# A change to a kernel

A Trainium2 kernel in Tile. Each change is traced through the code before it is run; then its result is given, and at the end why.

## The inputs

From the reference program:

~~~python
D_MODEL = 1024
BATCH = 1
SEQ = 256
DEPTH = 2
DEC_BATCH = 1
DEC_SEQ = 256
PAST_LEN = 128
HY_WIDTH = D_MODEL // 2
HY_ORDER = 2
FILT_EMB = 33
FILT_BANDS = (FILT_EMB - 1) // 2
FILT_HIDDEN = 64
DECAY_TARGET = 1e-2
FAST_DECAY_PCT = 0.3
SLOW_DECAY_PCT = 1.5
N_DIR = 2
HEAD_DIM = 64
N_Q_HEADS = (D_MODEL // 2) // HEAD_DIM
N_KV_HEADS = 2
GQA_GROUP = N_Q_HEADS // N_KV_HEADS
WINDOW = 128
BLOCK = 128
ROPE_THETA = 10000.0
ATTN_WIDTH = N_Q_HEADS * HEAD_DIM
KV_WIDTH = N_KV_HEADS * HEAD_DIM
HY_COLS = (HY_ORDER + 1) * HY_WIDTH
IN_COLS = HY_COLS + ATTN_WIDTH + 2 * KV_WIDTH + 2 * D_MODEL
SPLITS = (HY_COLS, HY_COLS + ATTN_WIDTH, HY_COLS + ATTN_WIDTH + KV_WIDTH,
          HY_COLS + ATTN_WIDTH + 2 * KV_WIDTH, HY_COLS + ATTN_WIDTH + 2 * KV_WIDTH + D_MODEL)
PEER_HEADS = 8
N_KEYS = 128
N_EXPERTS = N_KEYS * N_KEYS
PEER_TOPK = 16
PEER_QDIM = 256
PEER_HALF = PEER_QDIM // 2
PEER_CHUNK = 128
EPS = 1e-6
kernel_name = "hybrid_hyena_swa_peer_encoder"
~~~

The reference program's inputs, by name, type and shape:

~~~text
x_prompt: float32 [1, 256, 1024]
x_sample: float32 [1, 256, 1024]
c_prompt: float32 [1, 1024]
c_sample: float32 [1, 1024]
w_mod: float32 [2, 1024, 6144]
b_mod: float32 [2, 6144]
g_norm1: float32 [2, 1024]
g_norm2: float32 [2, 1024]
w_in: float32 [2, 1024, 4352]
conv_w: float32 [2, 3, 1536]
conv_b: float32 [2, 1536]
f_w1: float32 [2, 33, 64]
f_b1: float32 [2, 64]
f_freq: float32 [2, 64]
f_w2: float32 [2, 64, 64]
f_b2: float32 [2, 64]
f_w3: float32 [2, 64, 2048]
f_bias: float32 [2, 2, 512]
q_gain: float32 [2, 64]
k_gain: float32 [2, 64]
sink: float32 [2, 8]
w_pa: float32 [2, 512, 1024]
w_pb: float32 [2, 512, 1024]
w_out: float32 [2, 1024, 1024]
peer_wq: float32 [2, 1024, 2048]
peer_k1: float32 [2, 128, 128]
peer_k2: float32 [2, 128, 128]
peer_u: float32 [2, 16384, 1024]
peer_v: float32 [2, 16384, 1024]
~~~

## The kernel

This version passes the check below. Parts that the changes do not touch are left out, as marked.

~~~python
import math
from contextlib import ExitStack
import numpy as np
import concourse.bass as bass
import concourse.tile as tile
from concourse import mybir
from concourse._compat import with_exitstack
import concourse._compat as _compat
def _warn_once_fixed(msg, *args, **kwargs):
    pass
_compat.warn_once_per_call_stack = _warn_once_fixed
_compat.log.warn_once_per_call_stack = _warn_once_fixed
# ... lines 13 to 15 left out
RIGHT = 'right'
F16 = mybir.dt.float16
U32 = mybir.dt.uint32
AF = mybir.ActivationFunctionType
OP = mybir.AluOpType
# ... lines 21 to 23 left out
L = 2
T = 512
TS = 256
NT = 4
TD = 384
ND = TD // 16
VG = 8
# ... lines 31 to 37 stand in the diff
HYW = 512
NH = 8
TOPK = 16
# ... lines 41 to 50 left out
(C_BMOD, C_G1, C_G2, C_CW, C_CB, C_FB, C_QG, C_KG, C_FB1, C_FF, C_FB2, C_SINK, N_COLS) = (
    0, 48, 56, 64, 100, 112, 120, 121, 122, 123, 124, 125, 133)
@with_exitstack
def trunk(ctx, tc, xT, cT, c_rows, w_mod0, w_modT, cols, w_in, f_w1, f_w2, f_w3, w_pab, w_out, w_q, k12, u_tab, v_tab, u_rows,
          c_mat, c_zt, c_dec, c_dft, c_idft, c_rope, c_mask, yT):
    nc = tc.nc
    E = ctx.enter_context
    pers = E(tc.tile_pool(name="pers", bufs=1))
    wp = E(tc.tile_pool(name="wp", bufs=2))
# ... lines 60 to 70 stand in the diff
        gates_ = [[(w_in, l, 19 + 2 * i, N_IN), (w_in, l, 20 + 2 * i, N_IN)] for i in range(KD)]
        for i in range(4):
            order += gates_[i]
        for i in range(KD):
            order += [(w_pab, l, i, KD)] + (gates_[i + 4] if i + 4 < KD else [])
# ... lines 76 to 82 stand in the diff
    def load_next():
        src, l, i, n = order[st["load"]]
        r = wp.tile([128, 1024], F32, name="wraw", bufs=LOADS + 1)
        raw[st["load"]] = r
# ... lines 87 to 90 left out
        src, l, i, n = order[j]
# ... lines 92 to 98 left out
    def weight(src, l, i):
        j = st["use"]
        assert order[j][0].tensor.name == src.tensor.name and order[j][1:3] == (l, i), (order[j], i)
        while st["prep"] < min(len(order), j + PREPS + 1):
            prep_next()
        st["use"] += 1
        return ready.pop(j)
    def mm3(out, a, b, first, last):
        nc.tensor.matmul(out, lhsT=a[0], rhs=b[1], start=first, stop=False)
        nc.tensor.matmul(out, lhsT=a[0], rhs=b[0], start=False, stop=False)
        nc.tensor.matmul(out, lhsT=a[1], rhs=b[0], start=False, stop=last)
    def mm3_chunk(out, w, rhs, k0=0, k1=KD, n=T):
        for k in range(k0, k1):
            mm3(out, (w[0][:, k * 128:(k + 1) * 128], w[1][:, k * 128:(k + 1) * 128]),
                (rhs[0][:, k - k0, :n], rhs[1][:, k - k0, :n]), k == k0, k == k1 - 1)
# ... lines 114 to 116 left out
        nc.vector.tensor_scalar(m, src, scale, EPS, op0=OP.mult, op1=OP.add)
# ... lines 118 to 124 left out
    def run_all(gen):
        for _ in gen:
            pass
    def pull(gen, budget):
        while gen is not None and budget > 0:
            c = next(gen, None)
            if c is None:
                return None
# ... lines 133 to 152 stand in the diff
    gain = [pers.tile([128, 2, KD, 2], F32, name=f"gain{l}") for l in range(L)]
# ... lines 154 to 201 stand in the diff
        k = pool.tile([64, TS], F32, name="sk")
        nc.vector.tensor_scalar(k, a, INV2PI, MAGIC, op0=OP.mult, op1=OP.add)
        nc.vector.tensor_scalar(k, k, -MAGIC, None, op0=OP.add)
        for c in (PI2_A, PI2_B, PI2_C):
# ... lines 206 to 264 stand in the diff
                nc.vector.tensor_copy(ssum[:, t:t + 1], pt[t][:, 0:1])
            r = np_.tile([128, NT], F32, name="r")
            rsqrt(np_, r, ssum, 1.0 / D, "r")
            rb = bank([128, T], "rb")
            for t in range(NT):
# ... lines 270 to 300 stand in the diff
                return p
            def conv(i):
                p = proj(7 + i).rearrange("p (s t) -> p s t", s=2)
                o = hy[:, i, :].rearrange("p (s t) -> p s t", s=2)
                cw = [col[l][:, C_CW + 12 * j + i:C_CW + 12 * j + i + 1] for j in range(3)]
                nc.scalar.activation(o, p, AF.Identity, bias=col[l][:, C_CB + i:C_CB + i + 1], scale=cw[1])
                nc.vector.scalar_tensor_tensor(o[:, :, 1:], p[:, :, :TS - 1], cw[0], o[:, :, 1:],
# ... lines 308 to 324 stand in the diff
                for j in range(2):
                    p = proj(19 + 2 * i + j)
# ... lines 327 to 340 stand in the diff
                for i in range(4):
                    split(yaH[:, i, :], yaL[:, i, :], hy[:, i, :])
                for i in range(KD):
                    w = weight(w_pab, l, i)
                    sg = sgs.pop(i)
                    for j, y in ((1, (ybH, ybL)), (0, (yaH, yaL))):
                        p = bank([128, T], "pab")
                        mm3_chunk(p, w, y, 4 * j, 4 * j + 4)
                        nc.vector.tensor_mul(sg[j], sg[j], p)
# ... lines 350 to 364 stand in the diff
            if a < b:
                nc.vector.scalar_tensor_tensor(x[:, i, a:b], p[:, a - t0:b - t0], modc[l][:, at + i, s:s + 1],
                                               x[:, i, a:b], op0=OP.mult, op1=OP.add)
    def attention(l, ap, proj, yb):
# ... lines 369 to 375 left out
        pss = bank([128, NT, 6, 2], "qss")
        for n, i in enumerate((4, 5, 0, 1, 2, 3)):
            p = proj(n)
            sq = ap.tile([128, T], F32, name="qsq", bufs=2)
            nc.scalar.activation(sq, p, AF.Square)
# ... lines 381 to 387 stand in the diff
        nc.scalar.copy(vT, p)
        r = ap.tile([128, NT, 6, 2], F32, name="rq")
        rsqrt(ap, r, pss, 1.0 / 64, "rq")
# ... lines 391 to 402 left out
            rs = ap.tile([128, 2, TS], F32, name="rs", bufs=2)
# ... lines 404 to 432 left out
            es = ap.tile([128, NH], F32, name="es", bufs=2)
# ... lines 434 to 458 left out
                pt = ap.tile([128, 2, 2, 128], F32, name="pt", bufs=2)
# ... lines 460 to 467 left out
        for t in range(NT):
            if t + 1 < NT:
                S[t + 1] = soft(t + 1)
# ... lines 471 to 482 stand in the diff
                for c in range(4):
                    nc.tensor.transpose(p[:, c, :], hy[:, c, s * TS + t * 128:s * TS + (t + 1) * 128], ident)
                nc.scalar.copy(u[:, t, :], p.rearrange("p c n -> p (c n)"))
# ... lines 486 to 503 left out
        def inverse(o, s, Y):
            tc_ = slice(s * TS, (s + 1) * TS)
            for c in range(0, 4, 2):
# ... lines 507 to 513 left out
                for i in range(2):
                    fb = col[l][:, C_FB + 4 * o + c + i:C_FB + 4 * o + c + i + 1]
                    nc.vector.scalar_tensor_tensor(cy[:, i, :], hy[:, c + i, tc_], fb, p[:, i, :],
# ... lines 517 to 525 stand in the diff
            Y = []
            for s in range(2):
                Y.append(next(g[s]))
# ... lines 529 to 532 left out
    def top16(src, scr, v, ix):
        nc.vector.max(out=v[:, 0:8], in_=src)
        nc.vector.match_replace(out=scr, in_to_replace=v[:, 0:8], in_values=src, imm_value=NEG_TOP)
# ... lines 536 to 543 stand in the diff
                p = bank([128, NT, 128], "sc")
                for t in range(NT):
                    nc.tensor.matmul(p[:, t, :], lhsT=q[:, t * 128:(t + 1) * 128], rhs=kk[:, j, :],
                                     start=True, stop=True)
                s = qp.tile([128, NT, 128], F32, name="sc", bufs=3)
                nc.scalar.copy(s, p)
                for t in range(NT):
                    scr = qp.tile([128, 128], F32, name="scr", bufs=2)
                    top16(s[:, t, :], scr, val[:, t, j, h, :], ixu[:, t, j, h, :])
            last = None
            for h in range(NH):
                for j in range(2):
                    p = bank([128, T], "q")
                    mm3_chunk(p, weight(w_q, l, 2 * h + j), (hH, hL))
                    q = qp.tile([128, T], F32, name="qT", bufs=2)
                    nc.scalar.copy(q, p)
# ... lines 560 to 565 stand in the diff
        HB = 4
        shp = [128, HB, TOPK, TOPK]
        io16 = iota[:, None, None, 0:TOPK].to_broadcast(shp)
# ... lines 569 to 573 left out
        for at, i0, i1, n in CAND:
# ... lines 575 to 606 left out
                oh = rp.tile(shp, F32, name="oh")
# ... lines 608 to 619 left out
    def route_tiles(l, rp, rb, val, ixu, tiles):
        for t in range(TD // 128):
            while len(tiles) > 1:
                yield 1.0
            eg = rp.tile([128, 3, NH, TOPK], F32, name="eg", bufs=1)
            yield from route(rp, val, ixu, t, eg)
            p = bank([128, 3, 128], "egT")
# ... lines 627 to 651 stand in the diff
            nc.scalar.activation(stg[b][:, :, g * 4:g * 4 + 4].rearrange("p e t -> p t e"), p, AF.Copy,
                                 scale=1.0 / GSCALE)
            if g == 3:
                nc.scalar.dma_start(g_d[l][t * 8 + b], stg.pop(b))
# ... lines 656 to 683 stand in the diff
    def gathered(l, gp, rp, val, ixu, hrow, yrow):
        eg = gp.tile([128, 3, NH, TOPK], F32, name="egl")
        yield from route(rp, val, ixu, NT - 1, eg)
# ... lines 687 to 691 left out
        a = gp.tile([128, 128], F32, name="ga")
        rows = {}
        seq = [(tab, j) for tab in (u_rows, v_rows) for j in range(128)]
        AHEAD = 3
        def fetch(i):
            tab, j = seq[i]
            r = gp.tile([128, D], F32, name="row", bufs=AHEAD + 1)
            nc.gpsimd.indirect_dma_start(out=r[:, :], out_offset=None, in_=tab[:, :],
                                         in_offset=bass.IndirectOffsetOnAxis(ap=idx[:, j:j + 1], axis=0))
            rows[i] = r
        for i in range(AHEAD):
            fetch(i)
        for i, (tab, j) in enumerate(seq):
# ... lines 705 to 712 left out
                    nc.vector.tensor_mul(a[:, c], a[:, c], ef[:, 2, c])
            elif j == 0:
                nc.vector.tensor_scalar(yrow, r, a[:, 0:1], None, op0=OP.mult)
# ... lines 716 to 821 stand in the diff
        nc.sync.dma_start(yT[:, k:k + 2, :], x[:, k:k + 2, :])
def _constants():
    f32 = np.float32
    p = np.arange(128)
    ident = np.eye(128)
    rot = np.zeros((128, 128))
    for m in range(128):
        if m % 64 < 32:
            rot[m + 32, m] = -1.0
        else:
# ... lines 832 to 838 stand in the diff
    ang = (bands * w).astype(f32).astype(np.float64)
    zt = np.zeros((64, TS), f32)
# ... lines 841 to 849 stand in the diff
    dft = np.concatenate([np.cos(th), np.sin(th)], axis=1)
    dft = dft.reshape(2, 128, 512).transpose(1, 0, 2).astype(f32)
    wf = np.where(k == 0, 1.0, 2.0)[:, None] / n
    idft = np.concatenate([np.cos(th) * wf, np.sin(th) * wf], axis=0)
    idft = idft.reshape(4, 128, TS).transpose(1, 0, 2).astype(f32)
    inv = (10000.0 ** (-np.arange(0, 64, 2) / 64.0)).astype(f32)
    ra = (np.arange(TS, dtype=f32)[:, None] * inv[None, :]).astype(f32).astype(np.float64)
# ... lines 857 to 859 left out
    return dict(c_mat=mats, c_zt=zt, c_dec=dec, c_dft=dft, c_idft=idft, c_rope=rope, c_mask=mask)
def _chunks(w):
    l, k, n = w.shape
    return w.reshape(l, k // 128, 128, n // 128, 128).transpose(0, 3, 2, 1, 4).reshape(l, n // 128, 128, k)
def _arrays(a):
    a = {k: np.asarray(v) for k, v in a.items()}
    out = {}
    x = np.concatenate([a["x_prompt"][0], a["x_sample"][0]], axis=0)
    out["xT"] = x.T.reshape(KD, 128, T).transpose(1, 0, 2)
# ... lines 869 to 875 stand in the diff
        w = w.reshape(L, -1, 128)
        cols[:, :, at:at + w.shape[1]] = w.transpose(0, 2, 1)
    put(C_BMOD, a["b_mod"])
# ... lines 879 to 885 left out
    for at, n in ((C_FB1, "f_b1"), (C_FF, "f_freq"), (C_FB2, "f_b2")):
# ... lines 887 to 890 left out
    hy, q, k, v, ga, gb = np.split(w, [1536, 2048, 2176, 2304, 3328], axis=2)
# ... lines 892 to 923 left out
~~~

## The check

Each version is built for the chip and then run in the instruction-level simulator with its race detector on. The run must end, and the outputs must be finite and agree with the reference within bounds. A version can fail by a data race, a semaphore race, a deadlock, NaN or inf, wrong values, a read of memory that it has not written, or a refusal by the build. The simulator fills memory that was never written with NaN and refuses most reads of bytes that still belong to an earlier tile. Tile gives a tile its slot at its first write; tiles of one tag take their slots in the order in which the code first writes them, while other ready work may be reordered; a deadlock over slots is found when the kernel is built.

## Change 1, to the kernel above

~~~diff
--- before.py
+++ after.py
@@ -31,7 +31,9 @@
 NC = 64
 CAND = ((0, 0, 1, 16), (16, 1, 4, 8), (40, 4, 8, 4), (56, 8, 16, 1))
 GSCALE = 32768.0
-GU = 160
+GU = 128
+R0 = 104
+GEND = 101
 GT_RATE = 2.0
 D = 1024
 KD = 8
@@ -60,11 +62,14 @@
     ps = E(tc.tile_pool(name="ps", bufs=8, space=PSUM))
     dp = E(tc.tile_pool(name="dp", bufs=1, space=DRAM))
     v_rows = v_tab.rearrange("l c p n -> (l c p) n")
+    def pool(**kw):
+        return tc.tile_pool(reuse_waits="tile", **kw)
     def bank(shape, name="b"):
         return ps.tile(shape, F32, name=name, tag="b")
     def split(h, lo, src):
         nc.scalar.copy(h, src)
         return nc.vector.tensor_sub(lo, src, h.bitcast(F32))
+    V_ORDER = list(range(R0, 128)) + list(range(R0))
     order = []
     for l in range(L):
         order += [(w_in, l, i, N_IN) for i in range(19)]
@@ -76,7 +81,7 @@
         order += [(w_out, l, i, KD) for i in range(KD)]
         order += [(w_q, l, i, 16) for i in range(16)]
         order += [(u_tab, l, i, 128) for i in range(128)]
-        order += [(v_tab, l, i, 128) for i in range(128)]
+        order += [(v_tab, l, i, 128) for i in V_ORDER]
     st = dict(load=0, prep=0, use=0)
     raw, ready = {}, {}
     LOADS, PREPS = 3, 2
@@ -133,20 +138,12 @@
             budget -= c
         return gen
     x = pers.tile([128, KD, T], F32, name="x")
-    col = []
-    for l in range(L):
-        t = pers.tile([128, N_COLS], F32, name=f"col{l}")
-        nc.sync.dma_start(t, cols[l])
-        col.append(t)
-    for k in range(0, KD, 2):
-        nc.sync.dma_start(x[:, k:k + 2, :], xT[:, k:k + 2, :])
-    mats = pers.tile([128, 5, 128], F32, name="mats")
-    nc.sync.dma_start(mats, c_mat)
-    ident, rotm, blk, iota, ones = (mats[:, i, :] for i in range(5))
+    col = [pers.tile([128, N_COLS], F32, name=f"col{l}") for l in range(L)]
+    mats = pers.tile([128, 388], F32, name="mats")
+    nc.sync.dma_start(col[0], cols[0])
+    ident, rotm, iota = (mats[:, i * 128:(i + 1) * 128] for i in range(3))
+    halves, ones = mats[:, 384:386], mats[:, 386:388]
     iota2 = pers.tile([128, 128, 2], F16, name="iota2")
-    nc.vector.tensor_copy(iota2, iota[:, :, None].to_broadcast([128, 128, 2]))
-    iota16 = pers.tile([128, 128], F16, name="iota16")
-    nc.vector.tensor_copy(iota16, iota)
     hH = pers.tile([128, KD, T], F32R, name="hH")
     hL = pers.tile([128, KD, T], F32R, name="hL")
     modc = [pers.tile([128, 48, 2], F32, name=f"modc{l}") for l in range(L)]
@@ -154,48 +151,38 @@
     flt_d = [[dp.tile([128, 4, HYW], F32, name=f"flt_d{l}{o}") for o in range(2)] for l in range(L)]
     a_d = [dp.tile([128 // VG, 128, VG, TD], F32, name=f"a_d{l}") for l in range(L)]
     g_d = [dp.tile([ND, 128, 128, 16], F32, name=f"g_d{l}") for l in range(L)]
-    def mod_finish(l, part, src):
-        lo, hi = ((0, 16), (16, 48))[part]
-        nc.vector.tensor_add(modc[l][:, lo:hi, :], src,
-                             col[l][:, C_BMOD + lo:C_BMOD + hi, None].to_broadcast([128, hi - lo, 2]))
-        sc0, g0 = ((8, C_G1), (32, C_G2))[part]
-        nc.vector.scalar_tensor_tensor(gain[l][:, part], modc[l][:, sc0:sc0 + 8, :], 1.0,
-                                       col[l][:, g0:g0 + 8, None].to_broadcast([128, 8, 2]),
-                                       op0=OP.add, op1=OP.mult)
-    def modulation_first():
-        with tc.tile_pool(name="m0", bufs=1) as mp:
-            ct = mp.tile([128, KD, 2], F32, name="ct")
-            nc.sync.dma_start(ct, cT)
-            sct = mp.tile([128, KD, 2], F32, name="sct")
-            nc.scalar.activation(sct, ct, AF.Silu)
-            p = bank([128, 16, 2], "mod")
-            for j in list(range(8, 16)) + list(range(8)):
-                w = mp.tile([128, 1024], F32, name="mraw", bufs=8)
-                nc.sync.dma_start(w, w_mod0[j])
-                for k in range(KD):
-                    nc.tensor.matmul(p[:, j, :], lhsT=w[:, k * 128:(k + 1) * 128], rhs=sct[:, k, :],
-                                     start=k == 0, stop=k == KD - 1)
-            mod_finish(0, 0, p)
-    def modulation(l, part, mp, cb):
-        lo, hi = ((0, 16), (16, 48))[part]
-        acc = mp.tile([128, hi - lo, 2], F32, name=f"macc{part}")
+    def mod_finish(l, lo, hi):
+        m = modc[l][:, lo:hi, :]
+        nc.vector.tensor_add(m, m, col[l][:, C_BMOD + lo:C_BMOD + hi, None].to_broadcast([128, hi - lo, 2]))
+        for part, (sc0, g0) in enumerate(((8, C_G1), (32, C_G2))):
+            if lo <= sc0 < hi:
+                nc.vector.scalar_tensor_tensor(gain[l][:, part], modc[l][:, sc0:sc0 + 8, :], 1.0,
+                                               col[l][:, g0:g0 + 8, None].to_broadcast([128, 8, 2]),
+                                               op0=OP.add, op1=OP.mult)
+    def modulation(todo, mp, cb, bufs):
         ws = {}
-        def fetch(j):
-            if j < hi:
-                w = mp.tile([128, 1024], F32, name="mraw", bufs=3)
-                nc.sync.dma_start(w, w_modT[l, j])
-                ws[j] = w
-        fetch(lo)
-        fetch(lo + 1)
-        for j in range(lo, hi):
-            fetch(j + 2)
-            w = ws.pop(j)
+        def fetch(n):
+            if n < len(todo):
+                w = mp.tile([128, 1024], F32, name="mraw", bufs=bufs)
+                nc.sync.dma_start(w, w_modT[todo[n][0], todo[n][1]])
+                ws[n] = w
+        for n in range(bufs - 1):
+            fetch(n)
+        for n, (l, j) in enumerate(todo):
+            fetch(n + bufs - 1)
+            w = ws.pop(n)
             for s in range(2):
                 junk = mp.tile([128, 1024], BF16, name="junk")
                 nc.vector.scalar_tensor_tensor(junk, w, 1.0, cb[:, s, :], op0=OP.mult, op1=OP.mult,
-                                               accum_out=acc[:, j - lo, s:s + 1])
+                                               accum_out=modc[l][:, j, s:s + 1])
+            if j % 8 == 7:
+                mod_finish(l, j - 7, j + 1)
             yield 1
-        mod_finish(l, part, acc)
+    def load_cb(pool):
+        cb = pool.tile([128, 2, D], F32, name="cb")
+        nc.sync.dma_start(cb, c_rows[None].to_broadcast([128, 2, D]))
+        nc.scalar.activation(cb, cb, AF.Silu)
+        return cb
     def sine(pool, out, p, b, f):
         a = pool.tile([64, TS], F32, name="sa")
         nc.vector.tensor_scalar(a, p, b, f, op0=OP.add, op1=OP.mult)
@@ -206,59 +193,68 @@
             nc.vector.scalar_tensor_tensor(a, k, -c, a, op0=OP.mult, op1=OP.add)
         nc.vector.tensor_scalar(a, a, PI_LO, -PI_LO, op0=OP.min, op1=OP.max)
         nc.scalar.activation(out, a, AF.Sin)
-    def filters(l):
-        with tc.tile_pool(name=f"flt{l}", bufs=1) as fp:
-            zt = fp.tile([64, TS], F32, name="zt")
-            nc.sync.dma_start(zt, c_zt)
-            w12 = fp.tile([64, 2, 64], F32, name="w12")
-            nc.sync.dma_start(w12[:, 0, :], f_w1[l])
-            nc.sync.dma_start(w12[:, 1, :], f_w2[l])
-            w3 = fp.tile([64, 4, HYW], F32, name="w3")
-            nc.sync.dma_start(w3, f_w3[l].rearrange("k (j n) -> k j n", j=4))
-            dec = fp.tile([128, 2, 2, HYW], F32, name="dec")
-            nc.sync.dma_start(dec, c_dec)
-            dft = fp.tile([128, 2, 512], F32, name="dftf")
-            nc.sync.dma_start(dft, c_dft)
-            p = bank([64, TS], "fmlp")
-            nc.tensor.matmul(p, lhsT=w12[:, 0, :], rhs=zt, start=True, stop=True)
-            a1 = fp.tile([64, TS], F32, name="a1")
-            sine(fp, a1, p, col[l][0:64, C_FB1:C_FB1 + 1], col[l][0:64, C_FF:C_FF + 1])
-            p = bank([64, TS], "fmlp2")
-            nc.tensor.matmul(p, lhsT=w12[:, 1, :], rhs=a1, start=True, stop=True)
-            a2 = fp.tile([64, TS], F32, name="a2")
-            sine(fp, a2, p, col[l][0:64, C_FB2:C_FB2 + 1], col[l][0:64, C_FF:C_FF + 1])
-            if True:
-                for o in range(2):
-                    e = fp.tile([128, 2, 2, HYW], F32, name="e", bufs=2)
+    def filter_inputs(l, fp):
+        t = dict(zt=fp.tile([64, TS], F32, name="zt"), w12=fp.tile([64, 2, 64], F32, name="w12"),
+                 w3=fp.tile([64, 4, HYW], F32, name="w3"), dec=fp.tile([128, 2, HYW], F32, name="dec"),
+                 dft=fp.tile([128, 2, 512], F32, name="dftf"))
+        nc.sync.dma_start(t["zt"], c_zt)
+        nc.sync.dma_start(t["w12"][:, 0, :], f_w1[l])
+        nc.sync.dma_start(t["w12"][:, 1, :], f_w2[l])
+        nc.sync.dma_start(t["w3"], f_w3[l].rearrange("k (j n) -> k j n", j=4))
+        nc.sync.dma_start(t["dec"], c_dec)
+        nc.sync.dma_start(t["dft"], c_dft)
+        return t
+    def filters(l, fp, t):
+        w12, w3, dec, dft = t["w12"], t["w3"], t["dec"], t["dft"]
+        p = bank([64, TS], "fmlp")
+        nc.tensor.matmul(p, lhsT=w12[:, 0, :], rhs=t["zt"], start=True, stop=True)
+        a1 = fp.tile([64, TS], F32, name="a1")
+        sine(fp, a1, p, col[l][0:64, C_FB1:C_FB1 + 1], col[l][0:64, C_FF:C_FF + 1])
+        yield 1
+        p = bank([64, TS], "fmlp2")
+        nc.tensor.matmul(p, lhsT=w12[:, 1, :], rhs=a1, start=True, stop=True)
+        a2 = fp.tile([64, TS], F32, name="a2")
+        sine(fp, a2, p, col[l][0:64, C_FB2:C_FB2 + 1], col[l][0:64, C_FF:C_FF + 1])
+        yield 1
+        es = []
+        for o in range(2):
+            e = fp.tile([128, 2, 2, HYW], F32, name="e", bufs=2)
+            for t in range(2):
+                hd = []
+                for d in range(2):
+                    p = bank([128, HYW], "fh")
+                    nc.tensor.matmul(p, lhsT=a2[:, t * 128:(t + 1) * 128], rhs=w3[:, 2 * o + d, :],
+                                     start=True, stop=True)
+                    h = fp.tile([128, HYW], F32, name=f"h{d}")
+                    nc.vector.tensor_mul(h, p, dec[:, t, :])
+                    if d == 1 and t == 0:
+                        nc.vector.memset(h[0:1, :], 0.0)
+                    hd.append(h)
+                for s, op in enumerate((OP.add, OP.subtract)):
+                    nc.vector.tensor_tensor(e[:, t, s, :], hd[0], hd[1], op=op)
+                yield 1
+            es.append(e)
+        yield "dft"
+        for o, e in enumerate(es):
+            for s in range(2):
+                fs = fp.tile([128, 2, HYW], F32, name="fst", bufs=2)
+                for f in range(2):
+                    p = bank([128, HYW], "fd")
+                    c0 = s * 256 + f * 128
                     for t in range(2):
-                        hd = []
-                        for d in range(2):
-                            p = bank([128, HYW], "fh")
-                            nc.tensor.matmul(p, lhsT=a2[:, t * 128:(t + 1) * 128], rhs=w3[:, 2 * o + d, :],
-                                             start=True, stop=True)
-                            h = fp.tile([128, HYW], F32, name=f"h{d}", bufs=2)
-                            nc.vector.tensor_mul(h, p, dec[:, d, t, :])
-                            hd.append(h)
-                        for s, op in enumerate((OP.add, OP.subtract)):
-                            nc.vector.tensor_tensor(e[:, t, s, :], hd[0], hd[1], op=op)
-                    fs = fp.tile([128, 4, HYW], F32, name="fst", bufs=2)
-                    for s in range(2):
-                        for f in range(2):
-                            p = bank([128, HYW], "fd")
-                            c0 = s * 256 + f * 128
-                            for t in range(2):
-                                nc.tensor.matmul(p, lhsT=dft[:, t, c0:c0 + 128], rhs=e[:, t, s, :],
-                                                 start=t == 0, stop=t == 1)
-                            nc.scalar.copy(fs[:, s * 2 + f, :], p)
-                    nc.sync.dma_start(flt_d[l][o], fs)
-    def norm(l, part, rows=None):
-        with tc.tile_pool(name=f"nm{l}{part}", bufs=1) as np_:
+                        nc.tensor.matmul(p, lhsT=dft[:, t, c0:c0 + 128], rhs=e[:, t, s, :],
+                                         start=t == 0, stop=t == 1)
+                    nc.scalar.copy(fs[:, f, :], p)
+                    yield 1
+                nc.scalar.dma_start(flt_d[l][o][:, 2 * s:2 * s + 2, :], fs)
+    def norm(l, part, hq=None, filler=None):
+        with pool(name=f"nm{l}{part}", bufs=1) as np_:
             pt = [bank([128, 2], "ss") for _ in range(NT)]
             for k in range(KD):
                 sq = np_.tile([128, T], F32, name="sq", bufs=3)
                 nc.scalar.activation(sq, x[:, k, :], AF.Square)
                 for t in range(NT):
-                    nc.tensor.matmul(pt[t], lhsT=sq[:, t * 128:(t + 1) * 128], rhs=ones[:, 0:2],
+                    nc.tensor.matmul(pt[t], lhsT=sq[:, t * 128:(t + 1) * 128], rhs=ones,
                                      start=k == 0, stop=k == KD - 1)
             ssum = np_.tile([128, NT], F32, name="ssum")
             for t in range(NT):
@@ -270,31 +266,38 @@
                 nc.tensor.transpose(rb[:, t * 128:(t + 1) * 128], r[:, t:t + 1].to_broadcast([128, 128]), ident)
             sh = (0, 24)[part]
             for k in range(KD):
-                t1 = np_.tile([128, T], F32, name="t1", bufs=2)
-                nc.vector.tensor_mul(t1, x[:, k, :], rb)
-                hf = np_.tile([128, T], F32, name="hf", bufs=3)
-                for s in range(2):
-                    c = slice(s * TS, (s + 1) * TS)
-                    B, A = modc[l][:, sh + k, s:s + 1], gain[l][:, part, k, s:s + 1]
-                    if s:
-                        nc.scalar.activation(hf[:, c], t1[:, c], AF.Identity, bias=B, scale=A)
-                    else:
-                        nc.vector.tensor_scalar(hf[:, c], t1[:, c], A, B, op0=OP.mult, op1=OP.add)
-                split(hH[:, k, :], hL[:, k, :], hf)
-                if rows is not None:
-                    if k % 4 == 0:
-                        p = bank([128, 4, 128], "hn")
-                    nc.tensor.transpose(p[:, k % 4, :], hf[:, TD:], ident)
-                    if k % 4 == 3:
-                        nc.scalar.copy(rows[:, (k - 3) * 128:(k + 1) * 128], p.rearrange("p a b -> p (a b)"))
-    def mixer(l):
+                t1 = np_.tile([128, T], F32, name="t1", bufs=3)
+                half = [(slice(s * TS, (s + 1) * TS), modc[l][:, sh + k, s:s + 1], gain[l][:, part, k, s:s + 1])
+                        for s in range(2)]
+                for c, B, A in half:
+                    nc.vector.scalar_tensor_tensor(t1[:, c], x[:, k, c], A, rb[:, c], op0=OP.mult, op1=OP.mult)
+                for c, B, A in half:
+                    nc.scalar.activation(hH[:, k, c], t1[:, c], AF.Identity, bias=B)
+                if hq is not None:
+                    nc.scalar.activation(hq[:, k, :], t1[:, TD:], AF.Identity, bias=half[1][1])
+                for c, B, A in half:
+                    nc.vector.scalar_tensor_tensor(hL[:, k, c], t1[:, c], B, hH[:, k, c].bitcast(F32),
+                                                   op0=OP.add, op1=OP.subtract)
+                filler = pull(filler, 2)
+            run_all(filler or [])
+    def row_copy(hrow, hq):
+        for q in range(2):
+            p = bank([128, 4, 128], "hn")
+            for k in range(4):
+                nc.tensor.transpose(p[:, k, :], hq[:, 4 * q + k, :], ident)
+            nc.scalar.copy(hrow[:, q * 512:(q + 1) * 512], p.rearrange("p a b -> p (a b)"))
+    def mixer(l, fx):
         with ExitStack() as mx:
-            yp = mx.enter_context(tc.tile_pool(name=f"yp{l}", bufs=1))
+            yp = mx.enter_context(pool(name=f"yp{l}", bufs=1))
             hy = yp.tile([128, 12, T], F32, name="hy")
             yb = yp.tile([128, 4, T], F32, name="yb")
-            cb = yp.tile([128, 2, D], F32, name="cb")
-            nc.sync.dma_start(cb, c_rows[None].to_broadcast([128, 2, D]))
-            nc.scalar.activation(cb, cb, AF.Silu)
+            cb = load_cb(yp)
+            dft = yp.tile([128, 2, 512], F32, name="dft")
+            nc.sync.dma_start(dft, c_dft)
+            idft = yp.tile([128, 4, TS], F32, name="idft")
+            nc.sync.dma_start(idft, c_idft)
+            F = yp.tile([128, 4, HYW], F32, name="F")
+            md = modulation([(l, j) for j in range(16, 48)] + [(l + 1, j) for j in range(16) if l + 1 < L], yp, cb, 2)
             def proj(i):
                 p = bank([128, T], "zin")
                 mm3_chunk(p, weight(w_in, l, i), (hH, hL))
@@ -308,17 +311,17 @@
                                                op0=OP.mult, op1=OP.add)
                 nc.vector.scalar_tensor_tensor(o[:, :, :TS - 1], p[:, :, 1:], cw[2], o[:, :, :TS - 1],
                                                op0=OP.mult, op1=OP.add)
-            with tc.tile_pool(name=f"at{l}", bufs=1) as ap:
-                md = modulation(l, 1, ap, cb)
+            with pool(name=f"at{l}", bufs=1) as ap:
                 at = attention(l, ap, proj, yb)
                 next(at)
                 for i in range(12):
                     conv(i)
                     at = pull(at, 1)
-                    md = pull(md, 3 if i >= 4 else 2)
-                run_all(md or [])
+                    md = pull(md, 1)
+                nc.sync.dma_start(F, flt_d[l][0])
                 run_all(at or [])
-            sp = mx.enter_context(tc.tile_pool(name=f"sp{l}", bufs=4))
+            sx = ExitStack()
+            sp = sx.enter_context(pool(name=f"sp{l}", bufs=4))
             sgs = {}
             def gate(i):
                 sgs[i] = []
@@ -327,14 +330,14 @@
                     s = sp.tile([128, T], F32, name=f"sg{j}")
                     nc.scalar.activation(s, p, AF.Sigmoid)
                     sgs[i].append(s)
-            with tc.tile_pool(name=f"hp{l}", bufs=1) as hp:
-                for n, _ in enumerate(hyena(l, hp, hy)):
+            with pool(name=f"hp{l}", bufs=1) as hp:
+                for n, _ in enumerate(hyena(l, hp, hy, dft, idft, F)):
                     if n in (2, 5, 8):
                         gate(n // 3)
-            with tc.tile_pool(name=f"mg{l}", bufs=1) as mp:
-                md = modulation(l + 1, 0, mp, cb) if l + 1 < L else None
+                    md = pull(md, 1)
+            m = hy[:, 4:12, :]
+            with sx, pool(name=f"mg{l}", bufs=1) as mp:
                 yaH, yaL, ybH, ybL = (mp.tile([128, 4, T], F32R, name=f"y{i}") for i in range(4))
-                m = hy[:, 4:12, :]
                 gate(3)
                 for i in range(4):
                     split(ybH[:, i, :], ybL[:, i, :], yb[:, i, :])
@@ -350,15 +353,25 @@
                     nc.vector.tensor_add(m[:, i, :], sg[0], sg[1])
                     if i + 4 < KD:
                         gate(i + 4)
-                    md = pull(md, 1)
-                for i in range(KD):
-                    split(hH[:, i, :], hL[:, i, :], m[:, i, :])
-                for i in range(KD):
-                    p = bank([128, T], "out")
-                    mm3_chunk(p, weight(w_out, l, i), (hH, hL))
-                    residual(l, 16, i, p, 0, T)
                     md = pull(md, 2)
-                run_all(md or [])
+            fl = None
+            if l + 1 < L:
+                fp = fx.enter_context(pool(name=f"flt{l + 1}", bufs=1, side=RIGHT))
+                nc.sync.dma_start(col[l + 1], cols[l + 1])
+                fl = filters(l + 1, fp, filter_inputs(l + 1, fp))
+            for i in range(KD):
+                split(hH[:, i, :], hL[:, i, :], m[:, i, :])
+            for i in range(KD):
+                p = bank([128, T], "out")
+                mm3_chunk(p, weight(w_out, l, i), (hH, hL))
+                residual(l, 16, i, p, 0, T)
+                md = pull(md, 2)
+                if fl is not None and i < 6:
+                    next(fl)
+            run_all(md or [])
+            if fl is not None:
+                assert next(fl) == "dft"
+            return fl
     def residual(l, at, i, p, t0, t1):
         for s in range(2):
             a, b = max(t0, s * TS), min(t1, (s + 1) * TS)
@@ -381,7 +394,7 @@
             g = C_QG if i < 4 else C_KG
             nc.vector.tensor_scalar(qk[:, i, :], p, col[l][:, g:g + 1], None, op0=OP.mult)
             for t in range(NT):
-                nc.tensor.matmul(pss[:, t, i, :], lhsT=sq[:, t * 128:(t + 1) * 128], rhs=blk[:, 0:128:64],
+                nc.tensor.matmul(pss[:, t, i, :], lhsT=sq[:, t * 128:(t + 1) * 128], rhs=halves,
                                  start=True, stop=True)
         p = proj(6)
         vT = ap.tile([128, T], F32, name="vT")
@@ -471,12 +484,8 @@
                 yield 1
             values(t, S.pop(t))
             yield 1
-    def hyena(l, hp, hy):
-        dft = hp.tile([128, 2, 512], F32, name="dft")
-        nc.sync.dma_start(dft, c_dft)
-        idft = hp.tile([128, 4, TS], F32, name="idft")
-        nc.sync.dma_start(idft, c_idft)
-        def spectrum(o, s, F):
+    def hyena(l, hp, hy, dft, idft, F):
+        def spectrum(o, s):
             u = hp.tile([128, 2, HYW], F32, name="u", bufs=2)
             for t in range(2):
                 p = bank([128, 4, 128], "ut")
@@ -517,9 +526,9 @@
                                                    op0=OP.mult, op1=OP.add)
                 nc.vector.tensor_mul(hy[:, c:c + 2, tc_], cy, hy[:, 4 + 4 * o + c:6 + 4 * o + c, tc_])
         for o in range(2):
-            F = hp.tile([128, 4, HYW], F32, name="F")
-            nc.sync.dma_start(F, flt_d[l][o])
-            g = [spectrum(o, s, F) for s in range(2)]
+            if o:
+                nc.sync.dma_start(F, flt_d[l][o])
+            g = [spectrum(o, s) for s in range(2)]
             for s in range(2):
                 next(g[s])
                 yield 1
@@ -536,8 +545,8 @@
         nc.vector.max(out=v[:, 8:16], in_=scr)
         nc.vector.max_index(out=ix[:, 0:8], in_max=v[:, 0:8], in_values=src)
         nc.vector.max_index(out=ix[:, 8:16], in_max=v[:, 8:16], in_values=scr)
-    def queries(l, val, ixu):
-        with tc.tile_pool(name=f"qp{l}", bufs=1) as qp:
+    def queries(l, val, ixu, hrow, hq):
+        with pool(name=f"qp{l}", bufs=1) as qp:
             kk = qp.tile([128, 2, 128], F32, name="kk")
             nc.sync.dma_start(kk, k12[l])
             def scores(q, h, j):
@@ -560,6 +569,8 @@
                     if last is not None:
                         scores(*last)
                     last = (q, h, j)
+                    if (h, j) == (0, 1):
+                        row_copy(hrow, hq)
             scores(*last)
     ROUTED = 1000.0
     def route(rp, val, ixu, t, eg):
@@ -627,25 +638,25 @@
             for j in range(3):
                 nc.tensor.transpose(p[:, j, :], eg[:, j].rearrange("p a b -> p (a b)"), ident)
             E16 = rb.tile([128, 2, 128], F16, name="E16", bufs=2)
-            gs = rb.tile([128, 5, 128], F32, name="gs", bufs=2)
-            g16 = rp.tile([128, 2, 128], F16, name="g16", bufs=1)
+            gs = rb.tile([128, 3, 128], F32, name="gs", bufs=2)
+            g16 = rb.tile([128, 2, 128], F16, name="g16", bufs=2)
             nc.vector.tensor_copy(E16, p[:, 0:2])
-            nc.vector.tensor_copy(gs[:, 3], p[:, 0])
             nc.vector.tensor_scalar(gs[:, 2], p[:, 2], GSCALE, None, op0=OP.mult)
             nc.vector.tensor_copy(g16[:, 0], gs[:, 2])
             nc.vector.tensor_copy(gs[:, 0], g16[:, 0])
             nc.vector.tensor_sub(g16[:, 1], gs[:, 2], gs[:, 0])
             nc.vector.tensor_copy(gs[:, 1], g16[:, 1])
-            tiles.append((t, E16, gs))
+            tiles.append((t, E16, gs, g16))
             yield 1.2
     def gates(l, rp, tiles):
         stg = {}
         late = []
-        def finish(t, b, g, oh, o1):
+        def finish(t, b, g, oh, o1, o1v):
             p = bank([128, 4, 128], "G")
             for k in range(4):
                 for n in range(2):
-                    nc.tensor.matmul(p[:, k, :], lhsT=oh[:, 1, k // 2, :, k % 2], rhs=o1[:, k, n, :],
+                    nc.tensor.matmul(p[:, k, :], lhsT=oh[:, 1, k // 2, :, k % 2],
+                                     rhs=o1[:, k, n, :] if k < 2 else o1v[:, n, :, k % 2],
                                      start=n == 0, stop=n == 1)
             if g == 0:
                 stg[b] = rp.tile([128, 128, 16], F32, name="stg", bufs=2)
@@ -656,28 +667,26 @@
         for tt in range(TD // 128):
             while not tiles:
                 yield 1
-            t, E16, gs = tiles[0]
+            t, E16, gs, g16 = tiles[0]
             for b in range(8):
                 for g in range(4):
                     t0 = b * 16 + g * 4
                     oh = rp.tile([128, 2, 2, 128, 2], F16, name="o12", bufs=3)
-                    o1 = rp.tile([128, 4, 2, 128], F16, name="o1", bufs=2)
+                    o1 = rp.tile([128, 2, 2, 128], F16, name="o1", bufs=2)
+                    o1v = rp.tile([128, 2, 128, 2], F16, name="o1v", bufs=2)
                     for j in range(2):
                         src = E16[:, j, t0:t0 + 4].rearrange("p (g t) -> p g t", t=2)
                         nc.vector.tensor_tensor(oh[:, j], src[:, :, None, :].to_broadcast([128, 2, 128, 2]),
                                                 iota2[:, None].to_broadcast([128, 2, 128, 2]), op=OP.is_equal)
-                    for k in range(4):
+                    for k in range(2):
                         for n in range(2):
-                            c = slice(t0 + k, t0 + k + 1)
-                            if k == 3:
-                                nc.vector.tensor_scalar(o1[:, k, n, :], iota16, gs[:, 3, c], gs[:, n, c],
-                                                        op0=OP.is_equal, op1=OP.mult)
-                            else:
-                                nc.scalar.activation(o1[:, k, n, :], oh[:, 0, k // 2, :, k % 2], AF.Copy,
-                                                     scale=gs[:, n, c])
+                            nc.scalar.activation(o1[:, k, n, :], oh[:, 0, 0, :, k], AF.Copy,
+                                                 scale=gs[:, n, t0 + k:t0 + k + 1])
+                    nc.vector.tensor_tensor(o1v, oh[:, 0, 1, None].to_broadcast([128, 2, 128, 2]),
+                                            g16[:, :, None, t0 + 2:t0 + 4].to_broadcast([128, 2, 128, 2]), op=OP.mult)
                     if late:
                         finish(*late.pop(0))
-                    late.append((t, b, g, oh, o1))
+                    late.append((t, b, g, oh, o1, o1v))
                     yield 1
             finish(*late.pop(0))
             tiles.pop(0)
@@ -716,106 +725,158 @@
             else:
                 nc.vector.scalar_tensor_tensor(yrow, r, a[:, j:j + 1], yrow, op0=OP.mult, op1=OP.add)
             yield 1.15
-    def peer(l, hrow):
+    def peer(l, hrow, hq):
         with ExitStack() as px:
-            gp = px.enter_context(tc.tile_pool(name=f"gp{l}", bufs=1))
+            gp = px.enter_context(pool(name=f"gp{l}", bufs=1))
             yrow = gp.tile([128, D], F32, name="yrow")
             ra = ExitStack()
-            rp = ra.enter_context(tc.tile_pool(name=f"ra{l}", bufs=1, side=RIGHT))
+            rp = ra.enter_context(pool(name=f"ra{l}", bufs=1, side=RIGHT))
             val = rp.tile([128, NT, 2, NH, TOPK], F32, name="val")
             ixu = rp.tile([128, NT, 2, NH, TOPK], U32, name="ixu")
-            queries(l, val, ixu)
+            queries(l, val, ixu, hrow, hq)
             vx = ExitStack()
             vp = None
-            with tc.tile_pool(name=f"rt{l}", bufs=1) as rb:
-                ga = gathered(l, gp, rp, val, ixu, hrow, yrow)
-                tiles = []
-                rt = route_tiles(l, rp, rb, val, ixu, tiles)
-                gt = gates(l, rb, tiles)
-                done = 0
-                for c in range(128):
+            gx = ExitStack()
+            rb = gx.enter_context(pool(name=f"rt{l}", bufs=1))
+            ga = gathered(l, gp, rp, val, ixu, hrow, yrow)
+            tiles = []
+            rt = route_tiles(l, rp, rb, val, ixu, tiles)
+            gt = gates(l, rb, tiles)
+            res = {}
+            ablk, gblk = {}, {}
+            def fetch(c):
+                if c % 4 == 0 and c < R0:
+                    a4 = vp.tile([128, 4, TD], F32, name="va4", bufs=2)
+                    nc.sync.dma_start(a4, a_d[l][c // VG, :, c % VG:c % VG + 4, :])
+                    ablk[c // 4] = a4
+                if c % VG == 0:
+                    g4 = vp.tile([128, ND, VG, 16], F32, name="vg4", bufs=2)
+                    nc.sync.dma_start(g4, g_d[l][:, :, c:c + VG, :].rearrange("b p c t -> p b c t"))
+                    gblk[c // VG] = g4
+            def prep(n):
+                if n + 4 < 128:
+                    fetch(V_ORDER[n + 4])
+                c = V_ORDER[n]
+                a4, g4 = res[c // 4] if c >= R0 else ablk[c // 4], gblk[c // VG]
+                wf = vp.tile([128, TD], F32, name="wf", bufs=2)
+                nc.vector.tensor_mul(wf.rearrange("p (b t) -> p b t", t=16),
+                                     a4[:, c % 4, :].rearrange("p (b t) -> p b t", t=16), g4[:, :, c % VG, :])
+                sH = vp.tile([128, TD], F32R, name="sH", bufs=3)
+                sL = vp.tile([128, TD], F32R, name="sL", bufs=3)
+                split(sH, sL, wf)
+                return sH, sL
+            done = 0
+            gq = 0
+            for c in range(128):
+                p = bank([128, TD], "a")
+                mm3_chunk(p, weight(u_tab, l, c), (hH, hL), n=TD)
+                if c < R0:
                     if c % 2 == 0:
                         a2 = rb.tile([128, 2, TD], F32, name="a2", bufs=2)
-                    p = bank([128, TD], "a")
-                    mm3_chunk(p, weight(u_tab, l, c), (hH, hL), n=TD)
                     nc.scalar.activation(a2[:, c % 2, :], p, AF.Gelu)
                     if c % 2:
                         nc.scalar.dma_start(a_d[l][c // VG, :, c % VG - 1:c % VG + 1, :], a2)
-                    if done == 0:
-                        b = 2.6
-                        while b > 0 and not done:
-                            e = next(ga)
-                            b -= e
-                            if e == ROUTED:
-                                done, c0 = 1, c
-                    else:
-                        rt = pull(rt, 0.7 if tiles else 2.6)
-                        gt = pull(gt, 1)
-                        with tc.issue_after(st["last"]):
-                            while done - 1 < GU * (c - c0) / (127 - c0):
-                                next(ga)
-                                done += 1
-                    if rt is None and vp is None:
-                        ra.close()
-                        vp = vx.enter_context(tc.tile_pool(name=f"vp{l}", bufs=1, side=RIGHT))
-                assert rt is None and gt is None
+                else:
+                    if c % 4 == 0:
+                        res[c // 4] = rs.tile([128, 4, TD], F32, name=f"res{c // 4}")
+                    nc.scalar.activation(res[c // 4][:, c % 4, :], p, AF.Gelu)
+                if done == 0:
+                    b = 2.6
+                    while b > 0 and not done:
+                        e = next(ga)
+                        b -= e
+                        if e == ROUTED:
+                            done, c0 = 1, c
+                else:
+                    rt = pull(rt, 0.7 if tiles else 2.6)
+                    if tiles or gq:
+                        if gq == 0:
+                            c1 = c
+                            gq = 1
+                        while gt is not None and gq - 1 < 100 * (c + 1 - c1) / (GEND - c1):
+                            gt = pull(gt, 1)
+                            gq += 1
+                    with tc.issue_after(st["last"]):
+                        while done - 1 < GU * (c - c0) / (127 - c0):
+                            next(ga)
+                            done += 1
+                if rt is None and vp is None:
+                    ra.close()
+                    vp = vx.enter_context(pool(name=f"vp{l}", bufs=1, side=RIGHT))
+                if c == R0 - 1:
+                    assert rt is None and gt is None
+                    gx.close()
+                    rs = px.enter_context(pool(name=f"rs{l}", bufs=1))
+                if c == 116:
+                    for n in range(4):
+                        fetch(V_ORDER[n])
             with vx:
                 y = [bank([128, TD], f"y{d}") for d in range(KD)]
-                ablk, gblk = {}, {}
-                def fetch(c):
-                    if c % 4 == 0 and c < 128:
-                        a4 = vp.tile([128, 4, TD], F32, name="va4", bufs=2)
-                        nc.sync.dma_start(a4, a_d[l][c // VG, :, c % VG:c % VG + 4, :])
-                        ablk[c // 4] = a4
-                    if c % VG == 0 and c < 128:
-                        g4 = vp.tile([128, ND, VG, 16], F32, name="vg4", bufs=2)
-                        nc.sync.dma_start(g4, g_d[l][:, :, c:c + VG, :].rearrange("b p c t -> p b c t"))
-                        gblk[c // VG] = g4
-                def prep(c):
-                    fetch(c + 4)
-                    a4, g4 = ablk[c // 4], gblk[c // VG]
-                    wf = vp.tile([128, TD], F32, name="wf", bufs=2)
-                    nc.vector.tensor_mul(wf.rearrange("p (b t) -> p b t", t=16),
-                                         a4[:, c % 4, :].rearrange("p (b t) -> p b t", t=16), g4[:, :, c % VG, :])
-                    sH = vp.tile([128, TD], F32R, name="sH", bufs=3)
-                    sL = vp.tile([128, TD], F32R, name="sL", bufs=3)
-                    split(sH, sL, wf)
-                    return sH, sL
-                for c in range(4):
-                    fetch(c)
                 ready_s = [prep(0)]
-                for c in range(128):
-                    w = weight(v_tab, l, c)
-                    if c + 1 < 128:
-                        ready_s.append(prep(c + 1))
+                for n in range(128):
+                    w = weight(v_tab, l, V_ORDER[n])
+                    if n + 1 < 128:
+                        ready_s.append(prep(n + 1))
                     s = ready_s.pop(0)
                     for d in range(KD):
                         ds_ = slice(d * 128, (d + 1) * 128)
-                        mm3(y[d], (w[0][:, ds_], w[1][:, ds_]), s, c == 0, c == 127)
+                        mm3(y[d], (w[0][:, ds_], w[1][:, ds_]), s, n == 0, n == 127)
                     with tc.issue_after(st["last"]):
-                        while done - 1 < min(256, GU + (256 - GU) * (c + 1) / 126):
+                        while done - 1 < min(256, GU + (256 - GU) * (n + 1) / 124):
                             next(ga)
                             done += 1
                 run_all(ga)
-                for d in range(KD):
-                    residual(l, 40, d, y[d], 0, TD)
                 for q in range(2):
+                    for d in range(4 * q, 4 * q + 4):
+                        residual(l, 40, d, y[d], 0, TD)
                     p = bank([128, 4, 128], "yt")
                     for d in range(4):
                         nc.tensor.transpose(p[:, d, :], yrow[:, (4 * q + d) * 128:(4 * q + d + 1) * 128], ident)
                     for d in range(4):
                         residual(l, 40, 4 * q + d, p[:, d, :], TD, T)
-    modulation_first()
-    norm(0, 0)
-    filters(0)
+    with pool(name="f0", bufs=1) as fp:
+        mx = ExitStack()
+        mp = mx.enter_context(pool(name="m0", bufs=1))
+        ct = mp.tile([128, KD, 2], F32, name="ct")
+        nc.sync.dma_start(ct, cT)
+        fin = filter_inputs(0, fp)
+        cb = load_cb(mp)
+        sct = mp.tile([128, KD, 2], F32, name="sct")
+        nc.scalar.activation(sct, ct, AF.Silu)
+        md = modulation([(0, j) for j in range(8, 16)], mp, cb, 3)
+        wsh = []
+        for j in range(8):
+            w = mp.tile([128, 1024], F32, name=f"wsh{j}")
+            nc.sync.dma_start(w, w_mod0[j])
+            wsh.append(w)
+            if j == 0:
+                nc.sync.dma_start(mats, c_mat)
+            if j % 2:
+                nc.sync.dma_start(x[:, j - 1:j + 1, :], xT[:, j - 1:j + 1, :])
+        fl = filters(0, fp, fin)
+        p = bank([128, 8, 2], "mod")
+        for j in range(8):
+            fl = pull(fl, 1) if j < 6 else fl
+            md = pull(md, 1)
+            for k in range(KD):
+                nc.tensor.matmul(p[:, j, :], lhsT=wsh[j][:, k * 128:(k + 1) * 128], rhs=sct[:, k, :],
+                                 start=k == 0, stop=k == KD - 1)
+        nc.vector.tensor_copy(modc[0][:, 0:8, :], p)
+        mod_finish(0, 0, 8)
+        run_all(md or [])
+        assert next(fl) == "dft"
+        mx.close()
+        nc.vector.tensor_copy(iota2, iota[:, :, None].to_broadcast([128, 128, 2]))
+        norm(0, 0, filler=fl)
+    fx = ExitStack()
     for l in range(L):
-        mixer(l)
-        with tc.tile_pool(name=f"hr{l}", bufs=1) as hrp:
+        fl = mixer(l, fx)
+        with pool(name=f"hr{l}", bufs=1) as hrp, fx:
             hrow = hrp.tile([128, D], F32, name="hrow")
-            norm(l, 1, hrow)
-            if l + 1 < L:
-                filters(l + 1)
-            peer(l, hrow)
+            hq = hrp.tile([128, KD, 128], F32, name="hq")
+            norm(l, 1, hq, filler=fl)
+            fx.close()
+            peer(l, hrow, hq)
         if l + 1 < L:
             norm(l + 1, 0)
     for k in range(0, KD, 2):
@@ -832,7 +893,7 @@
             rot[m - 32, m] = 1.0
     blk = (p[:, None] // 64 == p[None, :] // 64).astype(float)
     iota = np.broadcast_to(p[None, :].astype(float), (128, 128))
-    mats = np.stack([ident, rot, blk, iota, np.ones((128, 128))], axis=1).astype(f32)
+    mats = np.concatenate([ident, rot, iota, blk[:, 0:128:64], np.ones((128, 2))], axis=1).astype(f32)
     t = np.arange(TS, dtype=f32) / f32(TS - 1)
     w = (f32(2.0 * math.pi) * np.arange(TS, dtype=f32)[:, None] / f32(TS)).astype(f32)
     bands = np.linspace(1e-4, 15, 16, dtype=f32)[None, :]
@@ -841,9 +902,7 @@
     zt[:33] = np.concatenate([t[:, None], np.cos(ang), -np.sin(ang)], axis=1).T
     deltas = np.linspace(math.log(1e-2) / 1.5, math.log(1e-2) / 0.3, HYW, dtype=f32)
     dec = np.exp((-t[:, None] * np.abs(deltas)).astype(f32).astype(np.float64))
-    dec1 = dec.copy()
-    dec1[0] = 0.0
-    dec = np.stack([dec, dec1]).reshape(2, 2, 128, HYW).transpose(2, 0, 1, 3).astype(f32)
+    dec = dec.reshape(2, 128, HYW).transpose(1, 0, 2).astype(f32)
     n = 2 * TS - 1
     k = np.arange(TS)
     th = 2.0 * math.pi * ((k[:, None] * k[None, :]) % n) / n
@@ -869,7 +928,7 @@
     c = np.concatenate([a["c_prompt"], a["c_sample"]], axis=0)
     out["cT"] = c.T.reshape(KD, 128, 2).transpose(1, 0, 2)
     out["c_rows"] = c
-    out["w_mod0"] = _chunks(a["w_mod"][:, :, :2 * D])[0]
+    out["w_mod0"] = _chunks(a["w_mod"][:, :, :D])[0]
     out["w_modT"] = a["w_mod"].transpose(0, 2, 1).reshape(L, 48, 128, D)
     cols = np.zeros((L, 128, N_COLS), np.float32)
     def put(at, w):
~~~

### Trace

1. The diff, hunk by hunk:
   - Constants: `GU`, `R0`, `GEND`.
   - A `pool` wrapper and `V_ORDER`; `order` follows it for `v_tab`.
   - `col[0]` is loaded early. `mats` becomes [128,388]. `iota16` goes.
   - `modulation` takes a `todo` list and accumulates into `modc`; `mod_finish` works per 8 columns.
   - `filters` becomes a generator with one `dec` copy.
   - `norm` gets `hq` and `filler`; `row_copy` is new.
   - `mixer` hoists `dft`, `idft`, `F`, runs one 48-item modulation and opens the next filters on the right side.
   - `halves` replaces `blk`. `hyena` takes its tables. `queries` calls `row_copy`.
   - `route_tiles` and `gates` use `g16` and `o1v`.
   - `peer` keeps chunks 104..127 in `res` tiles.
   - The start, the layer loop and the host arrays are rewritten.

2. `mats`: the host concatenates 128+128+128+2+2 = 388 columns. Device slices 0, 128, 256, 384:386 and 386:388 name the same blocks. `halves` is `blk[:, 0:128:64]`, the old operand. The DMA precedes the `iota2` copy and the first transpose. Names agree.

3. Start modulation. `w_mod0` now has 8 chunks, columns 0..7, matching `wsh`. The todo list gives columns 8..15. One `md` pull per j handles all eight; at j=15 `mod_finish(0, 8, 16)` makes `gain[0][:, 0]`. `mod_finish(0, 0, 8)` follows the PSUM copy into `modc[0]`. `col[0]` is already loaded. Closed.

4. Filters. The parameter `t` is shadowed by `for t in range(2)`; is `t["zt"]` read afterwards? It is read only in the first matmul, and the other entries are taken out first. Yields: 1, 1, then four, so 6, then `"dft"`. At the start `j < 6` gives 6 and the assert takes the seventh; in `mixer`, `i < 6` does likewise. The filler then yields 8 ones, and `run_all(filler or [])` ends it. The memset of `h[0:1, :]` for d=1, t=0 equals the old `dec1[0] = 0`. Closed.

5. `norm`. t1 = x·A·rb, hH = t1+B, hL = (t1+B)−hH: the same split. `hq` takes t1[:, 384:] with the sample bias, right since 384 is above 256. `row_copy` writes `hrow` in `queries` before `gathered` begins. Closed.

6. Gates. k<2 use `oh[:, 0, 0, :, k]` times `gs`; k=2,3 use `o1v[:, n, :, k % 2]`, made from `oh[:, 0, 1]` and `g16[:, n, t0+2:t0+4]`. `g16` holds the same high and low parts that `gs` was widened from, and a product with 0 or 1 is exact in fp16. `g16` moved to `rb` with `bufs=2`, like `E16`; at most two tiles wait. Both VectorE inputs are in SBUF and start at partition 0, so the different-quadrant hazard does not arise. Closed.

7. `peer`. `V_ORDER` starts 104..127, then 0. Fetches at c==116 take n=0..3: only g4 for block 13, as c ≥ R0 skips a4. `prep(0)` fetches 108, `prep(4)` fetches 112, `prep(20)` fetches chunk 0 and its a4. Third g4 (120) comes at prep(12), after block 13's last use at n=7. `res[26]`..`res[31]` are written at c=104..127 before use. Gate trips: 96 yields plus the end; the target passes 100 by c=100. Whether empty `tiles` wastes trips depends on `route`, whose yields are left out. `y` fills eight banks; `yt` needs one, and residuals 0..3 free theirs first. Closed on the printed lines.

8. Pools. Left: yp, sp, then hp or mg; `with sx, pool(...)` closes mg, then sp. Right: the flt pool is opened in `mixer` and closed by `fx.close()` before `ra` opens. Stack order holds.

9. `F`: layer filters are stored to `flt_d` by the scalar queue before the load in `mixer`; these are Tile-tracked DRAM tiles. `if o:` reloads after the o=0 spectra. Closed.

10. `col[1]`. Before, both loads sat at the top. Now the only write is `nc.sync.dma_start(col[l + 1], cols[l + 1])`, after the merge loop of `mixer(0)`. Who reads it first? The todo list is 32 items of layer 0, then 16 of layer 1. Item 39 is (1, 7), and j % 8 == 7 calls `mod_finish(1, 0, 8)`, which reads `col[1][:, C_BMOD:...]`. Is item 39 reached before the load?

11. Count of pulls in `mixer(0)` before the load. The conv loop: 12 trips of `pull(md, 1)` = 12. The merge loop: 8 trips of `pull(md, 2)` = 16. The hyena loop: one pull per yield. Per o, the first `for s` loop yields 2. After `Y.append(next(g[s]))` four lines are left out; they must hold the two inverses, and their yields are unseen. The printed gates at n = 2, 5, 8 demand at least 9 yields. With one yield per s after each step the count is 6 per o, 12 in all.

12. With 12 yields the sum is 12+12+16 = 40. The fortieth `next` runs n=39 and `mod_finish(1, 0, 8)` before its own yield. That is the second pull of trip i=7, just before the load is written. With 10 yields the sum is 38, item 37 is last, and the load comes first. Four hidden lines fit "yield, for, inverse, yield"; the first yield inside its loop, as in the printed neighbour loop, gives 12.

13. Consequence if 40. The add reads `col[1]` with no earlier write in program order, so Tile has no write to order it behind and the DMA cannot be the source. The bytes are unwritten, NaN in the simulator, and would feed the layer 1 shift. This would be certain on every schedule. The later mod_finish calls (item 47, and all of layer 1) come after the load.

14. Weighing. Everything else closes on the printed lines, apart from the pace of the gates. The `col[1]` load sits exactly at the fortieth pull, and the likeliest count of hyena yields puts the read first. Forecast: a read of memory never written, with a real chance of a pass should the hidden yields be fewer.

Verdict before the run: it reads memory that it has not written, or goes out of bounds (chance of passing: 36 in 100).

### Result

The version read memory that it had not written, or went out of bounds.

~~~text
RuntimeError: Attempt to read data for sbuf tensor col1_68 (id: 8) accessed memory that's uninitialized
~~~

## Trying a fix

Steps 10 to 13 found this fault: col1_68 is col[1], read by mod_finish(1, 0, 8) before its only load; id 8 merely labels the tensor. The load must precede the modulation, whatever the hidden yields, so it moves ahead of the line that creates md.

~~~diff
--- before.py
+++ after.py
@@ -298,4 +298,6 @@
             nc.sync.dma_start(idft, c_idft)
             F = yp.tile([128, 4, HYW], F32, name="F")
+            if l + 1 < L:
+                nc.sync.dma_start(col[l + 1], cols[l + 1])
             md = modulation([(l, j) for j in range(16, 48)] + [(l + 1, j) for j in range(16) if l + 1 < L], yp, cb, 2)
             def proj(i):
@@ -358,5 +360,4 @@
             if l + 1 < L:
                 fp = fx.enter_context(pool(name=f"flt{l + 1}", bufs=1, side=RIGHT))
-                nc.sync.dma_start(col[l + 1], cols[l + 1])
                 fl = filters(l + 1, fp, filter_inputs(l + 1, fp))
             for i in range(KD):
~~~

The load now comes before the first pull of md, so every read of col[1] has an earlier write in program order. It is still made once, into a persistent tile whose space does not change. The first fault may have hidden another in the later pools or the reordered V chunks; the printed lines show none, so a pass is likely. Chance of passing: 80 in 100.

The patched version passed the check.

The pass confirms that the moved load comes before every read of `col[1]`, and shows no second fault in the simulator; the patched version was not run on a chip. It cures the fault: the tile is really written first. It gives up only the late placement of that load, and `modulation` stays one list. The load could also stand at the start, beside `nc.sync.dma_start(col[0], cols[0])`.

## Why change 1 failed

The rule, from the simulator's refusal of unwritten bytes, is that a tile's load, where it is the tile's only write, must be written before its first reader. Tile tracks dependences by access history, so a later write cannot feed an earlier read. The old kernel loaded both layers' `col` at the top. A chip would be harmed too: by the code, stale bytes would enter the layer 1 shift. Not run.

The trace in hindsight. Steps 10 to 13 decided it. Step 4's "`run_all(filler or [])` ends it" is false: `norm` pulls two items a trip, so the fifth `pull(filler, 2)` already ends the generator and `run_all` gets an empty list; the conclusion stands. Step 7's "the target passes 100 by c=100" is loose: the target is exactly 100 at c=100, which still allows 100 pulls against the 97 needed when none is wasted. Steps 11 and 12 rested on a guess about four left-out lines; the result supports at least 12 yields. Step 7's gate pace rested on left-out `route` yields; the patched version's pass shows that its assert holds there.

To carry over. When a load is moved later while a generator's work list now crosses into the next layer, count the pulls before the load and compare them with the first item that reads the loaded tile.
